# A change to a kernel

A Trainium2 kernel in Tile. Each change is traced through the code before it is run; then its result is given, and at the end why.

## The inputs

From the reference program:

~~~python
D_MODEL = 1024
BATCH = 1
SEQ = 512
DEPTH = 2
GRID_W = 64
ROPE_THETA = 10000.0
Q_BLOCK = 128
NORM_EPS = 1e-6
BRANCH = D_MODEL // 2
D_MIX = 4 * BRANCH
SSM_HEAD = 64
SSM_HEADS = BRANCH // SSM_HEAD
SSM_GROUPS = 2
SSM_STATE = 128
SSM_CHUNK = 128
D_CONV = 5
SSM_CONV_CH = BRANCH + 2 * SSM_GROUPS * SSM_STATE
RWKV_HEAD = 64
RWKV_HEADS = BRANCH // RWKV_HEAD
RWKV_RANK = 64
RWKV_SHIFT_CH = 3 * BRANCH + 2 * RWKV_RANK
RWKV_GN_EPS = 64e-5
DIFF_HEADS = 4
DIFF_HEAD = BRANCH // (2 * DIFF_HEADS)
GQA_HEAD = 128
GQA_Q_HEADS = BRANCH // GQA_HEAD
GQA_KV_HEADS = 2
PROJ_SIZES = (
    BRANCH, SSM_CONV_CH, 2 * SSM_HEADS,
    RWKV_SHIFT_CH, BRANCH,
    BRANCH, BRANCH, BRANCH, BRANCH,
    BRANCH, GQA_KV_HEADS * GQA_HEAD, GQA_KV_HEADS * GQA_HEAD, BRANCH,
)
D_IN_PROJ = sum(PROJ_SIZES)
kernel_name = "hymba_style_bidir_ssd_rwkv7_diffattn_axialgqa"
_first_inputs = setup_inputs
_narrow_inputs = setup_inputs
~~~

The reference program's inputs, by name, type and shape:

~~~text
x: float32 [1, 512, 1024]
pre_norm_w: float32 [2, 1024]
post_norm_w: float32 [2, 1024]
w_in: float32 [2, 1024, 7312]
w_out: float32 [2, 2048, 1024]
conv_w: float32 [2, 5, 1024]
conv_b: float32 [2, 1024]
ssm_a_log: float32 [2, 2, 8]
ssm_dt_bias: float32 [2, 2, 8]
ssm_d: float32 [2, 8]
ssm_norm_w: float32 [2, 512]
rwkv_mu: float32 [2, 2, 1664]
rwkv_w0: float32 [2, 2, 512]
rwkv_w2: float32 [2, 2, 64, 512]
rwkv_a0: float32 [2, 512]
rwkv_a2: float32 [2, 64, 512]
rwkv_k_k: float32 [2, 512]
rwkv_k_a: float32 [2, 512]
rwkv_r_k: float32 [2, 8, 64]
rwkv_ln_w: float32 [2, 512]
rwkv_ln_b: float32 [2, 512]
diff_lambda: float32 [2, 4, 64]
diff_norm_w: float32 [2, 128]
gqa_q_norm_w: float32 [2, 128]
gqa_k_norm_w: float32 [2, 128]
~~~

## The kernel

This version passes the check below. Parts that the changes do not touch are left out, as marked.

~~~python
import math
from contextlib import ExitStack
import numpy as np
import concourse.bass as bass
import concourse.tile as tile
from concourse import mybir
from concourse._compat import with_exitstack
F32 = mybir.dt.float32
F32R = mybir.dt.float32r
AF = mybir.ActivationFunctionType
ALU = mybir.AluOpType
AX = mybir.AxisListType.X
PSUM = bass.MemoryType.PSUM
DRAM = bass.MemoryType.DRAM
DEPTH = 2
L = 512
D = 1024
EPS = 1e-6
GN_EPS = 64e-5
# ... lines 20 to 29 stand in the diff
F_S3 = 0.92
# ... lines 31 to 36 stand in the diff
END = 0.98
C_ID = 0
C_RMASK = 128
C_RST64 = 256
C_ONE = C_RST64 + 128
C_ZERO = C_ONE + 1
C_GNEPS = C_ONE + 3
C_RNB = C_ONE + 4
C_KN = C_ONE + 5
# ... lines 46 to 52 stand in the diff
C_CEN = C_ROT + 576
C_MEAN = C_CEN + 128
C_E = C_MEAN + 128
C_ALL = C_E + 32
V_MUF, V_MUB, V_W0, V_A0, V_KK, V_KA, V_RK, V_LNW, V_LNB, V_CW, V_CB = 0, 13, 26, 34, 38, 42, 46, 50, 54, 58, 98
# ... lines 58 to 60 left out
def trunk(ctx: ExitStack, tc: tile.TileContext, x_in, win, wwd, wdt, wout, w2a, cols, rows, sscal, consts, out, dbg=None,
          depth=DEPTH):
    nc = tc.nc
    V, G, S, PE, SY = nc.vector, nc.gpsimd, nc.scalar, nc.tensor, nc.sync
    def mm(o, lhsT, rhs, start, stop, skip=False):
        PE.matmul(o, lhsT, rhs, start=start, stop=stop, skip_group_check=skip)
    ctx0 = ExitStack()
    cpool = ctx.enter_context(tc.tile_pool(name="const", bufs=1))
    lpool = ctx.enter_context(tc.tile_pool(name="layer", bufs=1))
    hpool = ctx.enter_context(tc.tile_pool(name="hT", bufs=1))
# ... lines 71 to 75 left out
    npool = ctx0.enter_context(tc.tile_pool(name="np", bufs=2))
    xts = []
    def load_x(tt):
        xts.append(npool.tile([128, D], F32, tag="xt", name="xt", bufs=4))
        SY.dma_start(out=xts[tt], in_=x_in[tt * 128:tt * 128 + 128, :])
    load_x(0)
    cst = cpool.tile([128, C_N], F32, name="cst")
    SY.dma_start(out=cst, in_=consts[:, 0:C_N])
    ident = cst[:, C_ID:C_ID + 128]
    rmask = cst[:, C_RMASK:C_RMASK + 128]
# ... lines 86 to 91 stand in the diff
    cen2, mean2, selE = cr[:, 0:128], cr[:, 128:256], cr[:, 256:272]
    x_dram = dpool.tile([L, D], F32, name="x_dram")
    y_dram = [dpool.tile([128, L], F32, name=f"y_dram{n}") for n in range(12)]
    def tap(name, ap, dst=None):
        if dbg is not None and name in dbg:
            SY.dma_start(out=dbg[name] if dst is None else dst(dbg[name]), in_=ap)
    def rstd(pool, ss, n, inv, eps, mul=None, tag="rstd"):
        v = pool.tile([128, n], F32, tag=tag + "v", name=tag + "v")
        V.tensor_scalar(v, ss, inv, eps, op0=ALU.mult, op1=ALU.add)
        r = pool.tile([128, n], F32, tag=tag + "r", name=tag + "r")
        G.tensor_tensor(r, v, nhalf[:, 0:n], op=ALU.pow)
# ... lines 103 to 107 left out
    def load_w(src, n=512):
        wf = wpool.tile([128, n], F32, tag="wf", name="wf", bufs=3)
        SY.dma_start(out=wf, in_=src)
        return wf
    def split_w(src, pool=wpool, n=""):
        wf = load_w(src)
        hi = pool.tile([128, 512], F32R, tag="whi" + n, name="whi", bufs=1 if n else 4)
        lo = pool.tile([128, 512], F32R, tag="wlo" + n, name="wlo", bufs=1 if n else 4)
        S.activation(hi, wf, AF.Copy)
        G.tensor_tensor(lo, wf, hi.bitcast(F32), op=ALU.subtract)
        return hi, lo
    hT = {}
# ... lines 120 to 122 left out
        S.activation(sq, xt, AF.Square, accum_out=ss)
# ... lines 124 to 151 left out
    def proj_cm(i, g, ps, consume):
        banks = [ps.tile([128, L], F32, tag="pj", name="pjc") for _ in range(2)]
        for kq in range(4):
            hi, lo = split_w(win[i, g, :, kq * 512:(kq + 1) * 512])
            for c in range(2):
                for k in range(2):
                    kk = kq * 2 + k
                    sl = slice(k * 256 + c * 128, k * 256 + c * 128 + 128)
# ... lines 160 to 165 left out
    def low_rank(pw, ws, tt):
# ... lines 167 to 169 left out
        for k in range(8):
            hi, lo = ws[k // 4]
            sl = slice((k % 4) * 128, (k % 4) * 128 + 128)
# ... lines 173 to 175 left out
    def proj_early(i, g, ps, consume):
        ws = [split_w(win[i, g, :, kq * 512:(kq + 1) * 512]) for kq in range(4)]
        for tt in range(4):
            tk = slice(tt * 128, tt * 128 + 128)
            if tt % 2 == 0:
                bank = ps.tile([128, 2, 256], F32, tag="pj", name="pje")
            for kk in range(8):
                hi, lo = ws[kk // 2]
                sl = slice((kk % 2) * 256, (kk % 2) * 256 + 256)
# ... lines 185 to 191 left out
    def proj_tm(i, g, ps, consume):
        banks = [ps.tile([128, 2, 256], F32, tag="pj", name="pjt") for _ in range(2)]
        for kq in range(4):
            hi, lo = split_w(win[i, g, :, kq * 512:(kq + 1) * 512])
            for b in range(2):
                for t in range(2):
                    tk = slice((2 * b + t) * 128, (2 * b + t) * 128 + 128)
                    for k in range(2):
                        kk = kq * 2 + k
                        sl = slice(k * 256, k * 256 + 256)
                        o = banks[b][:, t, :]
                        mm(o, hT["hi"][:, kk, tk], hi[:, sl], kk == 0 and t == 0, False, True)
                        mm(o, hT["lo"][:, kk, tk], hi[:, sl], False, False, True)
                        mm(o, hT["hi"][:, kk, tk], lo[:, sl], False, kk == 7 and t == 1, True)
                if kq == 3:
                    consume(b, banks[b])
            yield 2.6 if kq == 3 else -2.6
    def rwkv(i, lay, pw, ps, rp, fill):
        c, dv = lay["cols"], lay["dv"]
        def lerp(raw, n, d, dst):
            t = rp.tile([128, L], F32, tag="tmp", name="lt", bufs=3)
            S.activation(t, raw[:, 1:513], AF.Identity, scale=dv[:, 13 * d + n:13 * d + n + 1])
            mu = c[:, V_MUF + 13 * d + n:V_MUF + 13 * d + n + 1]
            if d == 0:
                V.scalar_tensor_tensor(dst, raw[:, 0:512], mu, t, op0=ALU.mult, op1=ALU.add)
            else:
                V.scalar_tensor_tensor(dst[:, ::-1], raw[:, 2:514], mu, t, op0=ALU.mult, op1=ALU.add)
        def raw_tile(psum):
            raw = rp.tile([128, 514], F32, tag="raw", name="raw", bufs=3)
            G.memset(raw[:, 0:1], 0.0)
            G.memset(raw[:, 513:514], 0.0)
            S.activation(raw[:, 1:513], psum, AF.Copy)
            return raw
        raw = raw_tile(pw)
        low = [rp.tile([128, L], F32, tag=f"low{d}", name=f"low{d}") for d in range(2)]
# ... lines 227 to 229 left out
        fill(F_B0)
        def block_mm(o, m, src):
            hi = rp.tile([128, L], F32R, tag="bh", name="bh")
            lo = rp.tile([128, L], F32R, tag="bl", name="bl")
            S.activation(hi, src, AF.Copy)
# ... lines 235 to 241 stand in the diff
            def take(cc, bank):
                rw["rk"[cc]] = raw_tile(bank)
            yield from proj_cm(i, 2 * j, ps, take)
        def project_vg(j):
            rw = raws[j]
            def take(cc, bank):
                if cc == 0:
                    rw["v"] = raw_tile(bank)
                else:
                    g2 = rp.tile([128, L], F32, tag="gate", name="gate", bufs=2)
                    S.activation(g2, bank, AF.Tanh, scale=0.5)
                    V.scalar_tensor_tensor(g2, g2, 1.0, bank, op0=ALU.add, op1=ALU.mult)
                    rw["g"] = g2
            yield from proj_cm(i, 2 * j + 1, ps, take)
        sts = {}
        def prep(j):
            rw = raws[j]
            sts[j] = s = {"BK": [], "v": []}
# ... lines 260 to 266 stand in the diff
                return c[:, base + j:base + j + 1]
            def dcol(base):
                return dv[:, base + j:base + j + 1]
            tm = lambda nm, tag="tmp", bufs=3: rp.tile([128, L], F32, tag=tag, name=nm, bufs=bufs)
            v3 = lambda t: t.rearrange("p (c t) -> p c t", c=8)
            for d in range(2):
                r, k = [tm(f"l{nm}", f"l{nm}", 1) for nm in "rk"]
                lerp(rw["k"], 4 + j, d, k)
                sq = tm("sqk")
                S.activation(sq, k, AF.Square, scale=col(V_KK))
# ... lines 277 to 282 left out
                S.activation(thw, p1, AF.Tanh, scale=0.5, bias=dv[:, 26 + 4 * d + j:27 + 4 * d + j])
                V.tensor_scalar(thw, thw, 1.0, None, op0=ALU.add)
# ... lines 285 to 288 left out
                for n in range(0, L, 128):
                    V.tensor_tensor_scan(cs[:, n:n + 128], cst[:, C_RST64:C_RST64 + 128], thw[:, n:n + 128], 0.0,
                                         op0=ALU.mult, op1=ALU.add)
                rn = tm("rn", "kkn", 1)
                S.activation(rn, p3, AF.Relu, bias=cst[:, C_KN:C_KN + 1])
# ... lines 294 to 297 left out
                S.activation(tha, p2, AF.Tanh, scale=0.5, bias=dv[:, 34 + j:35 + j])
                lam = rp.tile([128, 8, 65], F32, tag="lam", name="lam")
                G.memset(lam[:, :, 0:1], 1.0)
                S.activation(lam[:, :, 1:65], v3(cs), AF.Exp, scale=-0.5 * CDEC)
                il = rp.tile([128, 8, 64], F32, tag="il", name="il")
                S.activation(il, v3(cs), AF.Exp, scale=0.5 * CDEC)
                G.tensor_scalar(lamC[:, d, :].unsqueeze(2), lam[:, :, 64:65], one, zero, op0=ALU.mult, op1=ALU.add)
                yield
                S.activation(rn, rn, AF.Ln, scale=float(2 ** 26), bias=cst[:, C_KN + 1:C_KN + 2])
                S.activation(rn, rn, AF.Exp, scale=-0.5, bias=cst[:, C_RNB:C_RNB + 1])
                yield
                kkn = rn
# ... lines 310 to 327 stand in the diff
                v = tm("lv", "lv", 2)
                lerp(rw["v"], 8 + j, d, v)
                s["v"].append(v)
                if d == 1 and j < 3:
                    fill.push(project_rk(j + 1))
                rk = tm("rk")
                V.scalar_tensor_tensor(rk, r, col(V_RK), kp, op0=ALU.mult, op1=ALU.mult)
                p4 = ps.tile([128, L], F32, tag="g", name="p4")
                block_mm(p4, mean2, rk)
                yield
                if d == 0:
                    V.scalar_tensor_tensor(bon, p4, 64.0, v, op0=ALU.mult, op1=ALU.mult)
                else:
                    bb = tm("bb")
# ... lines 342 to 464 stand in the diff
            pc = ps.tile([128, L], F32, tag="g", name="pc")
            block_mm(pc, cen2, ys)
            yield
            sqc = rp.tile([128, L], F32, tag="tmp", name="sqc", bufs=3)
            S.activation(sqc, pc, AF.Square)
# ... lines 470 to 472 left out
            rs = rp.tile([128, L], F32, tag="tmp", name="rs", bufs=3)
            S.activation(rs, pv, AF.Ln, bias=cst[:, C_GNEPS:C_GNEPS + 1])
            S.activation(rs, rs, AF.Exp, scale=-0.5)
            V.tensor_tensor(rs, pc, rs, op=ALU.mult)
            yield
            S.activation(rs, rs, AF.Identity, scale=col(V_LNW), bias=col(V_LNB))
            G.tensor_tensor(rs, rs, sts[j]["bon"], op=ALU.add)
            V.scalar_tensor_tensor(rs, rs, 0.5, raws[j]["g"], op0=ALU.mult, op1=ALU.mult)
            SY.dma_start(out=y_dram[j], in_=rs)
            tap("yb", rs, lambda a: a[:, j * 128:j * 128 + 128].rearrange("t c -> c t"))
            yield
        class Ahead:
            def __init__(self):
                self.gens = []
            def __call__(self, n=1):
                for _ in range(n):
                    while self.gens and next(self.gens[0], self) is self:
                        self.gens.pop(0)
            def finish(self):
                while self.gens:
                    self()
        ahead = Ahead()
        fill.push(project_rk(0))
        fill.finish()
        ahead.gens = [prep(0)]
        while ahead.gens:
# ... lines 499 to 560 stand in the diff
    def ssd(i, lay, ps, sp, op, yA, fill, more):
        c, ssc = lay["cols"], lay["ssc"]
        rws = load_row(i, R_SSM, 520, sp, "srow")
        rst = sp.tile([64, L], F32, tag="of", name="rst", bufs=2)
        SY.dma_start(out=rst, in_=consts[0:64, C_RST128:C_RST128 + 512])
# ... lines 566 to 569 left out
        for h, tag in enumerate(("whi", "wlo")):
            w = wpool.tile([128, 512], F32R, tag=tag, name=tag, bufs=4).rearrange("p (k a n) -> p k a n", k=4, a=2)
            S.activation(w[:, :, 0, :], wf[:, h], AF.Copy)
            G.tensor_tensor(w[:, :, 1, :], wf[:, h], w.bitcast(F32)[:, :, 0, :], op=ALU.subtract)
            ws.append(w.rearrange("p k a n -> p k (a n)"))
        fill.settle()
        pd = ps.tile([128, L], F32, tag="pj", name="pjd")
        for k in range(8):
            mm(pd, ws[k // 4][:, k % 4, :], hT["hi"][:, k, :], k == 0, False)
            mm(pd, ws[k // 4][:, k % 4, :], hT["lo"][:, k, :], False, k == 7)
        st = lambda nm, tag: sp.tile([64, L], F32, tag=tag, name=nm, bufs=1 if tag == "y" else 2)
        xb, e, u, ln, dt = st("xb", "ar"), st("se", "ar"), st("su", "mt"), st("sl", "mt"), st("sdt", "y")
        V.tensor_scalar(xb, pd[64:128, :], ssc[:, 1:2], None, op0=ALU.add)
        V.tensor_tensor(xb, xb, pd[0:64, :], op=ALU.add)
        V.scalar_tensor_tensor(e, xb, -1.0, xb, op0=ALU.mult, op1=ALU.min)
        S.activation(e, e, AF.Exp)
        V.tensor_scalar(u, e, 1.0, None, op0=ALU.add)
        S.activation(ln, u, AF.Ln)
        V.scalar_tensor_tensor(u, u, -1.0, e, op0=ALU.add, op1=ALU.subtract)
        V.tensor_tensor(ln, ln, u, op=ALU.subtract)
        V.scalar_tensor_tensor(dt, xb, 0.0, ln, op0=ALU.max, op1=ALU.add)
# ... lines 591 to 601 left out
        V.tensor_scalar(dt, dt, 0.125, None, op0=ALU.mult)
# ... lines 603 to 610 left out
        V.tensor_tensor(dec, dec, dt, op=ALU.mult)
        colT = sp.tile([128, 3, 4, 64], F32, tag="colT", name="colT")
        for n, src in enumerate((ac, dt, dec)):
# ... lines 614 to 662 left out
        for g in range(2):
# ... lines 664 to 670 left out
            for h in range(4):
                ex = []
                for d in range(2):
# ... lines 674 to 678 left out
                    ar = sp.tile([128, 4, 128], F32, tag="ar", name="ar", bufs=2)
# ... lines 680 to 702 left out
            for step in range(3):
                stp = ps.tile([128, 2, 256], F32, tag="g", name="stp")
                for d in range(2):
                    ch = step if d == 0 else 3 - step
# ... lines 707 to 727 left out
                of = sp.tile([128, 2, 256], F32, tag="of", name="of", bufs=2)
# ... lines 729 to 752 left out
    def softmax_rows(sc, ap):
        nm = ap.tile([128, 1], F32, tag="nm", name="nm", bufs=4)
        V.tensor_reduce(nm, sc, axis=AX, op=ALU.max, negate=True)
        p = ap.tile([128, L], F32, tag="p", name="p", bufs=2)
        sm = ap.tile([128, 1], F32, tag="sm", name="sm", bufs=4)
        S.activation(p, sc, AF.Exp, bias=nm, accum_out=sm)
# ... lines 759 to 761 left out
    def gate(i, g, ys, ps, ap):
        def take(b, bank):
            th = ap.tile([128, 2, 256], F32, tag="rt", name="gth", bufs=2)
# ... lines 765 to 770 left out
    def pT_av(p, va, qb, ps, ap):
        pt = ps.tile([128, 4, 128], F32, tag="g", name="ptp")
        for kt in range(4):
# ... lines 774 to 777 left out
        for kt in range(4):
            mm(ob, ptS[:, kt, :], va[:, kt, :], kt == 0, kt == 3)
        return ob
    def to_chan(qr, n, scale, ps, ap, parts=False):
        pt = ps.tile([128, 4, 128], F32, tag="g", name="pqt")
        for tt in range(4):
            PE.transpose(pt[:, tt, :], qr[:, tt, n * 128:n * 128 + 128], ident)
        if parts:
            pt = pt.rearrange("p a b -> p (a b)")
# ... lines 787 to 793 left out
    def rotate(x, cos, sin, shape, ap):
        m = x.shape[1]
        view = lambda a: a.rearrange("p (a b) t -> p a b t", a=shape[0]) if len(shape) == 2 else a
# ... lines 797 to 805 left out
    def attention(i, rws, rot, ps, ap):
# ... lines 807 to 811 left out
        V.tensor_reduce(le, lt, axis=AX, op=ALU.add)
# ... lines 813 to 817 left out
        vs, qs, qT, ys = {}, {}, {}, {}
        def head(n):
            ys[n] = ap.tile([128, 4, 128], F32, tag="y", name="y", bufs=3)
# ... lines 821 to 901 left out
        def gqa_attend(u):
            for h in range(2):
                y = head(2 * u - 4 + h)
                for qb in range(4):
                    sc = ps.tile([128, L], F32, tag="g", name="sc")
                    mm(sc, qT[u][h][:, qb * 128:qb * 128 + 128], qT[u][2], True, True)
                    p, r, _ = softmax_rows(sc, ap)
# ... lines 909 to 919 left out
        def weave(work, *loads):
            spent = {0: 0.0, 1: 0.0}
            gens = [work, (x for g in loads for x in g)]
# ... lines 923 to 950 left out
    class Filler:
        def __init__(self, *gens):
            self.gens, self.credit, self.whole, self.scale = list(gens), 0.0, True, 1.0
        def step(self):
            try:
                cost = next(self.gens[0])
                self.credit -= abs(cost)
                self.whole = cost >= 0
            except StopIteration:
                self.gens.pop(0)
                self.whole = True
# ... lines 962 to 972 left out
        def finish(self):
            while len(self.gens) >= self.mark:
                self.step()
# ... lines 976 to 979 left out
        def __init__(self, pool, bufs, names={}, other=None):
            self.pool, self.bufs, self.names, self.other = pool, bufs, names, other
        def tile(self, shape, dt, tag, name):
            tag = self.names.get(tag, tag)
            if tag not in self.bufs:
                return self.other.tile(shape, dt, tag, name)
            return self.pool.tile(shape, dt, tag=tag, name=name, bufs=self.bufs[tag])
# ... lines 987 to 993 left out
    psc = ctx.enter_context(tc.tile_pool(name="ps", bufs=1, space=PSUM, reuse_waits="tile"))
    ps = Bank(psc, {"pj": 2, "g": 2, "ga": 1})
    pa = Bank(psc, ps.bufs, {"g": "ga"})
    hT["hi"] = hpool.tile([128, 8, L], F32R, tag="hhi", name="hhi")
    hT["lo"] = hpool.tile([128, 8, L], F32R, tag="hlo", name="hlo")
    ws = [split_w(wwd[0, :, n * 512:n * 512 + 512], npool, str(n)) for n in range(2)]
    pw = ps.tile([128, L], F32, tag="pj", name="pjw")
# ... lines 1001 to 1005 left out
    for i in range(depth):
# ... lines 1007 to 1013 left out
        fill = Filler(attention(i, rws, rot, pa, ap))
        with tc.tile_pool(name="psr", bufs=1, space=PSUM, reuse_waits="tile") as psr, \
                tc.tile_pool(name="rw", bufs=1, reuse_waits="tile") as rp:
# ... lines 1017 to 1020 left out
        psm = left.enter_context(tc.tile_pool(name="psm", bufs=1, space=PSUM, reuse_waits="tile"))
        op = left.enter_context(tc.tile_pool(name="op", bufs=1, reuse_waits="tile"))
        pm = Bank(psm, {"mix": 3})
# ... lines 1024 to 1030 left out
        def split_y(kt, pool):
# ... lines 1032 to 1035 left out
            if 4 <= kt < 8:
                src = y
            else:
                src = ps.tile([128, L], F32, "pj", "ytr")
# ... lines 1040 to 1048 left out
        def split_wout(kt, hf, pool=wpool, n=""):
# ... lines 1050 to 1072 left out
        with tc.tile_pool(name="sd", bufs=1, reuse_waits="tile") as sp:
            ssd(i, lay, ps, sp, op, yA, fill, [turn(), accumulate(0, range(4, 16), None, start=True)])
            fill.drain()
        post = load_row(i, R_POST, D, op, "post")
        with tc.tile_pool(name="fin", bufs=2, reuse_waits="tile") as fp:
# ... lines 1078 to 1093 left out
            if not last:
                hT["hi"] = hpool.tile([128, 8, L], F32R, tag="hhi", name="hhi")
                hT["lo"] = hpool.tile([128, 8, L], F32R, tag="hlo", name="hlo")
                pw = ps.tile([128, L], F32, tag="pj", name="pjw")
            ws = [split_wout(kt, 1, fp, str(kt)) for kt in rest]
            wl = []
            def finish(tt):
                square(tt, 1)
                xt = fp.tile([128, D], F32, tag="xt", name="xt")
                SY.dma_start(out=xt, in_=x_src[tt * 128:tt * 128 + 128, :])
                s1 = fp.tile([128, 1], F32, tag="ms1", name="ms1")
                V.tensor_tensor(s1, ss[:, tt, 0:1], ss[:, tt, 1:2], op=ALU.add)
                r = rstd(fp, s1, 1, 1.0 / D, EPS, tag="po")
                t1 = fp.tile([128, D], F32, tag="t1", name="t1")
                V.scalar_tensor_tensor(t1[:, 512:], mix[1][tt], r[:, 0:1], post[:, 512:], op0=ALU.mult, op1=ALU.mult)
                V.scalar_tensor_tensor(t1[:, 0:512], m0[:, tt, :], r[:, 0:1], xt[:, 0:512], op0=ALU.mult, op1=ALU.add)
                G.tensor_tensor(t1[:, 512:], t1[:, 512:], xt[:, 512:], op=ALU.add)
                for hf in range(2):
                    cs = slice(hf * 512, hf * 512 + 512)
                    SY.dma_start(out=x_dst[tt * 128:tt * 128 + 128, cs], in_=t1[:, cs])
                if not last:
                    pre_norm(t1, tt, nl, fp, ps, "g")
                    if not wl:
                        wl.extend(split_w(wwd[i + 1, :, n * 512:n * 512 + 512], fp, str(n)) for n in range(2))
                    low_rank(pw, wl, tt)
            for tt in range(4 + N_LAG):
                if tt < 4:
                    for kt in rest:
                        add_to(mix[1][tt], kt, tt, ws[kt - rest[0]], False, kt == 15)
                if tt >= N_LAG:
                    finish(tt - N_LAG)
        right.close()
        left.close()
        if not last:
            lay = nl
def _consts():
    c = np.zeros((128, C_ALL), np.float32)
    p = np.arange(128)
    c[:, C_ID:C_ID + 128] = np.eye(128)
    blk = (p[:, None] // 64 == p[None, :] // 64).astype(np.float32)
    c[:, C_CEN:C_CEN + 128] = np.eye(128) - blk / 64
    c[:, C_MEAN:C_MEAN + 128] = blk / 64
    s, t = p % 64, p % 64
    strict = (s[:, None] < t[None, :])
    incl = (s[:, None] <= t[None, :])
    m = np.where(p[None, :] < 64, strict, incl).astype(np.float32)
    c[:, C_RMASK:C_RMASK + 128] = m
# ... lines 1141 to 1146 stand in the diff
    c[:, C_RST64:C_RST64 + 128] = (n[:128] % 64 != 0)
    c[:, C_RST128:C_RST128 + 512] = (n % 128 != 0)
    inv = (np.float32(10000.0) ** (-np.arange(32, dtype=np.float32) / np.float32(32))).astype(np.float32)
    pos = n.astype(np.float32)
    def tables(ps):
        a = (ps[:, None] * inv[None, :]).astype(np.float32)
        co, si = np.cos(a), np.sin(a)
# ... lines 1154 to 1156 left out
    rc, rs = tables((n // 64).astype(np.float32))
    cc, cs = tables((p % 64).astype(np.float32))
    c[:, C_ROT:C_CEN] = np.concatenate([lay(co), lay(si), lay(rc), lay(rs), cc, cs], 1)
# ... lines 1160 to 1169 left out
def _group_columns():
# ... lines 1171 to 1175 left out
    for j in range(4):
        gs.append(r(ru + 128 * j, 128) + r(ru + 512 + 128 * j, 128))
# ... lines 1178 to 1192 left out
def _arrays(inp):
# ... lines 1194 to 1207 left out
    for j in range(4):
        sl = slice(j * 128, j * 128 + 128)
# ... lines 1210 to 1227 left out
def kernel(**inputs):
# ... lines 1229 to 1232 left out
    args = [nc.dram_tensor(f"in_{k}_dram", v.shape, F32, kind="ExternalInput").ap() for k, v in arrays.items()]
    args.append(nc.dram_tensor("out_0_dram", (L, D), F32, kind="ExternalOutput").ap())
# ... lines 1235 to 1238 left out
~~~

## The check

Each version is built for the chip and then run in the instruction-level simulator with its race detector on. The run must end, and the outputs must be finite and agree with the reference within bounds. A version can fail by a data race, a semaphore race, a deadlock, NaN or inf, wrong values, a read of memory that it has not written, or a refusal by the build. The simulator fills memory that was never written with NaN and refuses most reads of bytes that still belong to an earlier tile. Tile gives a tile its slot at its first write; tiles of one tag take their slots in the order in which the code first writes them, while other ready work may be reordered; a deadlock over slots is found when the kernel is built. The race detector takes semaphore waits and drains, with what follows from them, as order. Queue order serves between TensorE's matmuls and transposes, except in the row-tile case below; on another engine it does not order a compute instruction's write after an earlier compute instruction's read, whatever the distance. It also counts as data races, when nothing orders them, two engines on one PSUM bank and 32-partition quadrant, reads included; two matmuls from different row tiles of one tiling mode into one bank and quadrant; and two Pool instructions in which different Q7 cores both read or both write the same 16 partitions, the cores being counted from each operand's start partition. A wait on an engine's compute instruction covers its earlier compute instructions. Most reads of SBUF or PSUM bytes last written under another tensor's name are refused, padding included.

## Change 1, to the kernel above

~~~diff
--- before.py
+++ after.py
@@ -20,10 +20,9 @@
 CDEC = math.exp(-0.5)
 LN2 = math.log(2.0)
 F_P0 = 0.92
-F_SV = 0.7
-F_BU = 0.8
-F_CH = 2.3
-F_C3 = 3.0
+F_SV = 2.0
+F_MG = 2.5
+F_CH = 3.5
 F_GN = 19.48
 F_S1 = 0.54
 F_S2 = 0.67
@@ -31,6 +30,7 @@
 F_S4 = 1.0
 F_S5 = 2.2
 RATIO = 0.93
+C_LAG = 5
 F_B0 = 10.3
 N_RS = 5
 N_LAG = 1
@@ -46,7 +46,8 @@
 C_NHALF = C_ONE + 7
 C_NOM = C_NHALF + 16
 C_TH = C_NOM + 64
-C_N = C_TH + 2
+C_I64 = C_TH + 2
+C_N = C_I64 + 64
 C_MNEG = C_N
 C_RST128 = C_N + 256
 C_ROT = C_N + 768
@@ -86,6 +87,7 @@
     one = cst[:, C_ONE:C_ONE + 1]
     zero = cst[:, C_ZERO:C_ZERO + 1]
     nomask = cst[:, C_NOM:C_NOM + 64]
+    id64 = cst[:, C_I64:C_I64 + 64]
     th = [cst[:, C_TH + n:C_TH + n + 1] for n in range(2)]
     nhalf = cst[:, C_NHALF:C_NHALF + 16]
     cr = cpool.tile([128, 288], F32R, name="cr")
@@ -235,7 +237,7 @@
             G.tensor_tensor(lo, src, hi.bitcast(F32), op=ALU.subtract)
             mm(o, m, hi, True, False)
             mm(o, m, lo, False, True)
-        AR = rp.tile([128, 4, 2, 8, 64], F32, tag="AR", name="AR")
+        AR = rp.tile([128, 3, 2, 8, 64], F32, tag="AR", name="AR")
         raws = {}
         def project_rk(j):
             raws[j] = rw = {}
@@ -260,7 +262,7 @@
             fill.push(project_vg(j))
             w2 = rp.tile([128, 256], F32, tag="w2", name="w2")
             SY.dma_start(out=w2, in_=w2a[i, j])
-            s["a"], s["r"] = Aa, Ar = AR[:, j % 2], AR[:, 2 + j % 2]
+            s["a"], s["r"] = Aa, Ar = AR[:, 0], AR[:, 1 + j % 2]
             s["lamC"] = lamC = rp.tile([128, 2, 8], F32, tag="lamC", name="lamC", bufs=2)
             s["bon"] = bon = rp.tile([128, L], F32, tag="bon", name="bon", bufs=2)
             def col(base):
@@ -310,18 +312,18 @@
                 V.scalar_tensor_tensor(kkn, k, col(V_KK), rn, op0=ALU.mult, op1=ALU.mult)
                 V.tensor_tensor(Ar[:, d], v3(r), lam[:, :, 1:65], op=ALU.mult)
                 yield
-                BK = rp.tile([128, 8, 2, 64], F32, tag="BK", name="BK", bufs=2)
+                BK = rp.tile([128, 2, 8, 64], F32, tag="BK", name="BK", bufs=2)
                 s["BK"].append(BK)
                 ka = tm("ka")
                 S.activation(ka, tha, AF.Identity, scale=dcol(38), bias=dcol(42))
                 kp = k
                 V.tensor_tensor(kp, ka, k, op=ALU.mult)
-                G.tensor_tensor(BK[:, :, 1, :], v3(kp), il, op=ALU.mult)
+                G.tensor_tensor(BK[:, 1], v3(kp), il, op=ALU.mult)
                 yield
                 V.tensor_tensor(Aa[:, d], v3(kkn), lam[:, :, 0:64], op=ALU.mult)
                 b1 = tm("b1")
                 V.scalar_tensor_tensor(b1, tha, 1.0, kkn, op0=ALU.add, op1=ALU.mult)
-                V.scalar_tensor_tensor(BK[:, :, 0, :], v3(b1), -0.5, il, op0=ALU.mult, op1=ALU.mult)
+                V.scalar_tensor_tensor(BK[:, 0], v3(b1), -0.5, il, op0=ALU.mult, op1=ALU.mult)
                 yield
                 if d == 0:
                     fill.finish()
@@ -342,123 +344,52 @@
                     V.scalar_tensor_tensor(bb, p4, 64.0, v, op0=ALU.mult, op1=ALU.mult)
                     G.tensor_tensor(bon, bon, bb[:, ::-1], op=ALU.add)
                 yield
-        AT = [rp.tile([128, 2, 8, 2, 64], F32, tag=f"AT{n}", name=f"AT{n}") for n in range(2)]
-        BT = rp.tile([128, 2, 8, 64], F32, tag="BT", name="BT")
+        AT = [rp.tile([128, 2, 2, 4, 2, 64], F32, tag=f"AT{n}", name=f"AT{n}") for n in range(2)]
+        VT = rp.tile([128, 2, 2, 4, 64], F32, tag="VT", name="VT")
         half = [slice(0, 64), slice(64, 128)]
         quad = [(slice(32 * q, 32 * q + 32), slice(32 * (q % 2), 32 * (q % 2) + 32)) for q in range(4)]
-        unit = lambda t, q: t[quad[q][0], :, :, quad[q][1]].rearrange("p d c (h t) -> p t h (d c)", h=2)
-        both = [(cc, e) for cc in range(8) for e in range(2)]
-        bank = lambda nm: ps.tile([128, 8, 64], F32, tag="g", name=nm)
-        clear = lambda o: mm(o, cr[:, 272:273].to_broadcast([128, 128]), hT["hi"][:, 0, :], True, True)
+        each = [(cp, e, p) for cp in range(4) for e in range(2) for p in range(2)]
+        every = [(d, cp, e, p) for d in range(2) for cp, e, p in each]
+        ba, br = AT[0][:, :, :, :, 0, :], AT[0][:, :, :, :, 1, :]
+        ka, kr = AT[1][:, :, :, :, 0, :], AT[1][:, :, :, :, 1, :]
+        def banks(tags, shape, nm):
+            return [ps.tile(shape, F32, tag=t, name=nm) for t in tags]
+        G2, C2 = ("g", "g"), ("ch0", "ch1")
+        zeros = cr[:, 272:273].to_broadcast([128, 128])
+        nought = lambda o, start: mm(o, zeros, hT["hi"][:, 0, 0:o.shape[-1]], start, True, not start)
         rev = lambda d, cc: slice((7 * d + (1 - 2 * d) * cc) * 64, (7 * d + (1 - 2 * d) * cc) * 64 + 64)
-        def products(j, m):
-            ar = AR[:, j % 2:j % 2 + 3:2]
-            to = AT[(j + m) % 2]
+        tokens = lambda nm, tag: rp.tile([128, 2, 2, 4, 64], F32, tag=tag, name=nm, bufs=1)
+        flat = lambda t: t.rearrange("p d c t -> p (d c) t")
+        def products(j, m, tags=G2):
+            ar = AR[:, 0:2 + j % 2:1 + j % 2]
             for d in range(2):
                 BK = sts[j]["BK"][d]
-                for c0 in (0, 4):
-                    pa = ps.tile([128, 4, 128], F32, tag="g", name="pa")
-                    for cc in range(4):
-                        for e in range(2):
-                            mm(pa[half[e], cc, :].rearrange("p (a t) -> p a t", a=2), BK[half[e], c0 + cc, m, :],
-                               ar[half[e], :, d, c0 + cc, :], True, True)
-                    V.tensor_tensor(to[:, d, c0:c0 + 4].rearrange("p c a t -> p c (a t)"), pa,
+                pa = banks(tags, [128, 4, 128], "pa")
+                for cp, e, p in each:
+                    mm(pa[e][half[p], cp, :].rearrange("p (a t) -> p a t", a=2), BK[half[e], m, 2 * cp + p, :],
+                       ar[half[e], :, d, 2 * cp + p, :], True, True)
+                for e in range(2):
+                    V.tensor_tensor(AT[m][:, e, d].rearrange("p c a t -> p c (a t)"), pa[e],
                                     rmask.unsqueeze(1).to_broadcast([128, 4, 128]), op=ALU.mult)
-                    yield
-        def turned(src, to, d):
-            pt = bank("pt")
-            for cc, e in both:
-                mm(pt[half[e], cc, :], src(cc)[half[e]], ident[half[e], half[e]], True, True)
-            S.activation(to[:, d], pt, AF.Copy)
-        def solve(j):
-            yield from products(j, 0)
+                yield
+        def turned(src, nm):
+            pt = ps.tile([128, 4, 128], F32, tag="g", name=nm)
+            for cp in range(4):
+                PE.transpose(pt[:, cp, :], src[:, cp * 128:cp * 128 + 128], ident)
+            return pt.rearrange("p c (e k) -> p e c k", e=2)
+        chans = lambda t: t.rearrange("p c t -> p (c t)")
+        def by_tokens(j):
             s = sts[j]
-            ba = AT[j % 2][:, :, :, 0, :]
-            sv = rp.tile([128, 1024], F32, tag="sv", name="sv", bufs=1)
-            As = sv[:, 0:512].rearrange("p (t s) -> p t s", t=16)
-            As2 = sv[:, 512:768].rearrange("p (t s) -> p t s", t=16)
-            Ti = sv[:, 768:1024].rearrange("p (t s) -> p t s", t=16)
-            DT = rp.tile([128, 2, 8, 64], F32, tag="dt", name="DT", bufs=1)
-            DN = rp.tile([128, 2, 8, 64], F32, tag="dn", name="DN", bufs=2)
-            s["TT"] = DN
-            close = DT[:, 0].rearrange("p c t -> p (c t)")
-            G.memset(DN, 0.0)
-            thu = lambda t, q: t[quad[q][0]].rearrange("p (t h u) -> p t h u", t=16, h=2)
-            for q in range(4):
-                S.activation(thu(close, q), unit(ba, q), AF.Copy)
-            yield
-            V.transpose(out=sv[:, 0:512], in_=close)
-            V.scalar_tensor_tensor(As2, As[:, :, 0:16], th[0], As[:, :, 16:32], op0=ALU.mult, op1=ALU.add)
-            G.memset(sv[:, 768:1024], 0.0)
-            G.memset(sv[:, 768:1024:17], 1.0)
-            G.memset(DT, 0.0)
-            bam = AT[j % 2].rearrange("p d c a t -> p (d c) a t")[:, :, 0, :]
-            G.tensor_tensor(bam, bam, nomask.unsqueeze(1).to_broadcast([128, 16, 64]), op=ALU.mult)
-            yield
-            for jj in range(15):
-                n = 15 - jj
-                ot = rp.tile([128, 64], F32, tag="ot", name="ot", bufs=1)
-                o3 = ot[:, 0:n * (jj + 1)].rearrange("p (a b) -> p a b", a=n)
-                V.tensor_tensor(o3, As2[:, jj + 1:16, jj:jj + 1].to_broadcast([128, n, jj + 1]),
-                                Ti[:, jj:jj + 1, 0:jj + 1].to_broadcast([128, n, jj + 1]), op=ALU.mult)
-                V.tensor_tensor(Ti[:, jj + 1:16, 0:jj + 1], Ti[:, jj + 1:16, 0:jj + 1], o3, op=ALU.add)
-                yield
-            Dx = sv[:, 0:512].rearrange("p (t h s) -> p t h s", t=16, h=2)
-            for h in range(2):
-                V.tensor_scalar(Dx[:, :, h, :], Ti, th[h], None, op0=ALU.mult)
-            for to, view in ((DN, "p t h s -> p s h t"), (DT, None)):
-                close = sv[:, 512:1024]
-                V.transpose(out=close.rearrange("p (t h s) -> p t h s", t=16, h=2), in_=Dx.rearrange(view) if view else Dx)
-                for q in range(4):
-                    S.activation(unit(to, q), thu(close, q), AF.Copy)
-                yield
-            Mp = rp.tile([128, 2, 8, 64], F32, tag="sv", name="Mp", bufs=1)
+            yield from products(j, 1)
+            s["KT"], s["A"] = tokens("KT", "kt"), tokens("A", "ta")
             for d in range(2):
-                pm = bank("pm")
-                for cc, e in both:
-                    mm(pm[half[e], cc, :], ba[half[e], d, cc, :], DN[half[e], d, cc, :], True, True)
-                S.activation(Mp[:, d], pm, AF.Copy)
-            yield
-            for n in range(3):
-                for d in range(2):
-                    ph = bank("ph")
-                    for cc, e in both:
-                        mm(ph[half[e], cc, :], Mp[half[e], d, cc, :], (DN if n else DT)[half[e], d, cc, :], True, True)
-                    V.tensor_tensor(DN[:, d], ph, DT[:, d], op=ALU.add)
-                yield
-            s["V"] = rp.tile([128, 2, 8, 64], F32, tag="sv", name="VT", bufs=1)
-            s["K"] = rp.tile([128, 2, 8, 64], F32, tag="dt", name="KT", bufs=1)
-            for d in range(2):
-                turned(lambda cc: s["v"][d][:, cc * 64:cc * 64 + 64], s["V"], d)
-                yield
-                turned(lambda cc: s["BK"][d][:, cc, 1, :], s["K"], d)
-                yield
-        def bulk(j):
-            s = sts[j]
-            VT, KT, ba, ka = s["V"], s["K"], AT[j % 2][:, :, :, 0, :], AT[1 - j % 2]
-            yield from products(j, 1)
-            for d in range(2):
-                px = bank("px")
-                for cc, e in both:
-                    mm(px[half[e], cc, :], ka[half[e], d, cc, 0, :], VT[half[e], d, cc, :], True, True)
-                S.activation(ba[:, d], px, AF.Copy)
-                yield
-            for d in range(2):
-                turned(lambda cc: s["BK"][d][:, cc, 0, :], BT, d)
-                yield
-            s["KV"] = KV = rp.tile([128, 2, 8, 64], F32, tag="kv", name="KV", bufs=1)
-            for d in range(2):
-                pk = bank("pk")
-                for cc, e in both[:14]:
-                    mm(pk[half[e], cc, :], KT[half[e], d, cc, :], VT[half[e], d, cc, :], True, True)
-                V.tensor_tensor(KV[:, d, 0:7], pk[:, 0:7, :], s["lamC"][:, d, 0:7].unsqueeze(2).to_broadcast([128, 7, 64]),
-                                op=ALU.mult)
-                yield
-            s["yb"] = yb = ps.tile([128, L], F32, tag="yb", name="yb")
-            clear(yb)
-            for d in range(2):
-                for cc, e in both:
-                    mm(yb[half[e], rev(d, cc)], VT[half[e], d, cc, :], ka[half[e], d, cc, 1, ::1 - 2 * d], False, True, True)
+                S.activation(VT[:, :, d], turned(s["v"][d], "pv5"), AF.Copy)
+                S.activation(s["KT"][:, :, d], turned(chans(s["BK"][d][:, 1]), "pk5"), AF.Copy)
+                yield
+                pt = turned(chans(s["a"][:, d]), "pa5")
+                S.activation(s["A"][:, 0, d], pt[:, 0], AF.Copy)
+                for p in range(2):
+                    S.activation(s["A"][half[1 - p], 1, d], pt[half[p], 1], AF.Copy)
                 yield
         def norm(j, ys):
             col = lambda base: c[:, base + j:base + j + 1]
@@ -499,62 +430,163 @@
             ahead()
             fill(F_P0)
         fill.credit = 0.0
-        fill.scale = END * 299.5 / (30 * F_SV + 48 * F_BU + 72 * F_CH + 24 * F_C3 + F_GN)
-        for _ in solve(0):
-            fill(F_SV)
+        fill.scale = END * 299.5 / (4 * (15 * F_SV + 9 * F_MG + 7 * F_CH) + F_GN)
+        for _ in products(0, 0):
+            pass
         ys = None
         for j in range(4):
-            for _ in bulk(j):
-                fill(F_BU)
-            Aa, Ar, lamC, TT, KV, yb = (sts[j][n] for n in ("a", "r", "lamC", "TT", "KV", "yb"))
-            ba, br = AT[j % 2][:, :, :, 0, :], AT[j % 2][:, :, :, 1, :]
+            s = sts[j]
+            Ar, lamC = s["r"], s["lamC"]
+            ahead.gens = [by_tokens(j)]
             if j:
                 ahead.gens.append(norm(j - 1, ys))
             if j < 3:
                 fill.finish()
-                ahead.gens += [prep(j + 1), solve(j + 1)]
-            def step(n):
-                ahead(2 + (n == 0))
-                fill(F_CH if j < 3 else F_C3)
-            St = [None, None]
-            for cc in range(8):
-                bks = [ps.tile([128, 8, 64], F32, tag=f"ch{d}", name=f"bk{d}") for d in range(2)]
+                ahead.gens.append(prep(j + 1))
+            def step(n, us):
+                ahead(n)
+                fill(us)
+            unit = lambda t, q: t[quad[q][0], :, :, :, quad[q][1]].rearrange("p e d c (h t) -> p t h (e d c)", h=2)
+            thu = lambda t, q: t[quad[q][0]].rearrange("p (t h u) -> p t h u", t=16, h=2)
+            sv = rp.tile([128, 1024], F32, tag="sv", name="sv", bufs=1)
+            As = sv[:, 0:512].rearrange("p (t s) -> p t s", t=16)
+            As2 = sv[:, 512:768].rearrange("p (t s) -> p t s", t=16)
+            Ti = sv[:, 768:1024].rearrange("p (t s) -> p t s", t=16)
+            DT, DN = tokens("DT", "dt"), tokens("DN", "dn")
+            close = DT[:, 0].rearrange("p d c t -> p (d c t)")
+            G.memset(DN, 0.0)
+            G.memset(sv[:, 768:1024], 0.0)
+            G.memset(sv[:, 768:1024:17], 1.0)
+            for q in range(4):
+                S.activation(thu(close, q), unit(ba, q), AF.Copy)
+            V.transpose(out=sv[:, 0:512], in_=close)
+            V.scalar_tensor_tensor(As2, As[:, :, 0:16], th[0], As[:, :, 16:32], op0=ALU.mult, op1=ALU.add)
+            G.memset(DT, 0.0)
+            bam = AT[0].rearrange("p e d c a t -> p (e d c) a t")[:, :, 0, :]
+            G.tensor_tensor(bam, bam, nomask.unsqueeze(1).to_broadcast([128, 16, 64]), op=ALU.mult)
+            for jj in range(15):
+                step(1, F_SV)
+                n = 15 - jj
+                ot = rp.tile([128, 64], F32, tag="ot", name="ot", bufs=1)
+                o3 = ot[:, 0:n * (jj + 1)].rearrange("p (a b) -> p a b", a=n)
+                V.tensor_tensor(o3, As2[:, jj + 1:16, jj:jj + 1].to_broadcast([128, n, jj + 1]),
+                                Ti[:, jj:jj + 1, 0:jj + 1].to_broadcast([128, n, jj + 1]), op=ALU.mult)
+                V.tensor_tensor(Ti[:, jj + 1:16, 0:jj + 1], Ti[:, jj + 1:16, 0:jj + 1], o3, op=ALU.add)
+            Dx = sv[:, 0:512].rearrange("p (t h s) -> p t h s", t=16, h=2)
+            for h in range(2):
+                V.tensor_scalar(Dx[:, :, h, :], Ti, th[h], None, op0=ALU.mult)
+            close = sv[:, 512:1024]
+            V.transpose(out=close.rearrange("p (t h s) -> p t h s", t=16, h=2), in_=Dx.rearrange("p t h s -> p s h t"))
+            for q in range(4):
+                S.activation(unit(DN, q), thu(close, q), AF.Copy)
+            V.transpose(out=close, in_=sv[:, 0:512])
+            for q in range(4):
+                for e in range(2):
+                    S.activation(unit(DT, (q + 2 * e) % 4)[:, :, :, 8 * e:8 * e + 8], thu(close, q)[:, :, :, 8 * e:8 * e + 8],
+                                 AF.Copy)
+            step(1, F_MG)
+            Mp = tokens("Mp", "sv")
+            pm = banks(G2, [128, 8, 64], "pm")
+            for d, cp, e, p in every:
+                mm(pm[e][half[p ^ e], 4 * d + cp, :], ba[half[p], e, d, cp, :], DN[half[p], e, d, cp, :], True, True)
+            S.activation(flat(Mp[:, 0]), pm[0], AF.Copy)
+            V.tensor_copy(flat(Mp[:, 1]), pm[1])
+            for d in range(2):
+                S.activation(ba[:, :, d], turned(chans(s["BK"][d][:, 0]), "pb5"), AF.Copy)
+            step(1, F_MG)
+            for n in range(3):
+                ph = banks(C2, [128, 8, 64], "ph")
+                for e in range(2):
+                    for d in range(2):
+                        for cp in range(4):
+                            for p in range(2):
+                                mm(ph[e][half[p], 4 * d + cp, :], Mp[half[p], e, d, cp, :],
+                                   (DN if n else DT)[half[p], e, d, cp, :], True, True)
+                    V.tensor_tensor(flat(DN[:, e]), ph[e], flat(DT[:, e]), op=ALU.add)
+                step(1, F_MG)
+            TT, KT, A = DN, s["KT"], s["A"]
+            X0 = tokens("X0", "sv")
+            px = banks(G2, [128, 8, 64], "px")
+            for d, cp, e, p in every:
+                mm(px[e][half[p ^ e], 4 * d + cp, :], ka[half[p], e, d, cp, :], VT[half[p], e, d, cp, :], True, True)
+            S.activation(flat(X0[:, 0]), px[0], AF.Copy)
+            V.tensor_copy(flat(X0[:, 1]), px[1])
+            step(1, F_MG)
+            U0 = tokens("U0", "dt")
+            pu = banks(C2, [128, 8, 64], "pu")
+            for d, cp, e, p in every:
+                mm(pu[e][half[p], 4 * d + cp, :], TT[half[p ^ e], e, d, cp, :], X0[half[p ^ e], e, d, cp, :], True, True)
+            S.activation(flat(U0[:, 0]), pu[0], AF.Copy)
+            V.tensor_copy(flat(U0[:, 1]), pu[1])
+            pw = banks(G2, [128, 8, 64], "pw")
+            for d, cp, e, p in every:
+                mm(pw[e][half[p], 4 * d + cp, :], TT[half[p ^ e], e, d, cp, :], A[half[p ^ e], e, d, cp, :], True, True)
+            step(1, F_MG)
+            Q = rp.tile([128, 2, 8, 64], F32, tag="sv", name="Q", bufs=1)
+            pq = banks(C2, [128, 8, 64], "pq")
+            for n, (d, cp, e, p) in enumerate(every):
+                mm(pq[p][half[e], 4 * d + cp, :], KT[half[p], e, d, cp, :], VT[half[p], e, d, cp, :], n < 4, False, True)
+            for d, cp, e, p in every:
+                mm(pq[p][half[e], 4 * d + cp, :], ba[half[p], e, d, cp, :], U0[half[p], e, d, cp, :], False, True, True)
+            for p in range(2):
+                V.tensor_tensor(Q[:, :, p::2], pq[p].rearrange("p (d c) v -> p d c v", d=2),
+                                lamC[:, :, p::2].unsqueeze(3).to_broadcast([128, 2, 4, 64]), op=ALU.mult)
+            W = tokens("W", "kt")
+            S.activation(flat(W[:, 0]), pw[0], AF.Copy)
+            V.tensor_copy(flat(W[:, 1]), pw[1])
+            step(1, F_MG)
+            P = rp.tile([128, 2, 8, 64], F32, tag="dn", name="P", bufs=1)
+            R = rp.tile([128, 2, 8, 64], F32, tag="ta", name="R", bufs=1)
+            for d in range(2):
+                pp = banks(C2 if d else G2, [128, 4, 128], "pp")
+                for cp, e, p in each:
+                    mm(pp[p][half[e], cp, :].rearrange("p (a t) -> p a t", a=2), W[half[p], e, d, cp, :],
+                       AT[0][half[p], e, d, cp, :, :], True, True)
+                for p in range(2):
+                    V.tensor_tensor(P[:, d, p::2, :], pp[p][:, :, 0:64], id64.unsqueeze(1).to_broadcast([128, 4, 64]),
+                                    op=ALU.add)
+                    V.tensor_tensor(R[:, d, p::2, :], pp[p][:, :, 64:128], Ar[:, d, p::2, :], op=ALU.add)
+            step(1, F_MG)
+            Y0 = rp.tile([128, 2, 4, 64], F32, tag="kt", name="Y0", bufs=1)
+            py = banks(G2, [128, 4, 64], "py")
+            for b in range(2):
+                nought(py[b].rearrange("p c t -> p (c t)"), True)
+            for d in range(2):
+                if d:
+                    for b in range(2):
+                        nought(py[b].rearrange("p c t -> p (c t)"), False)
+                for lhs, rhs in ((VT, kr), (U0, br)):
+                    for cp, e, p in each:
+                        mm(py[p ^ d][half[e], 3 - cp if d else cp, :], lhs[half[p], e, d, cp, :],
+                           rhs[half[p], e, d, cp, ::1 - 2 * d], False, True, True)
+            for b in range(2):
+                S.activation(Y0[:, b], py[b], AF.Copy)
+            yb = ps.tile([128, L], F32, tag="yb", name="yb")
+            nought(yb, True)
+            St = [Q[:, d, 0, :] for d in range(2)]
+            for cc in range(1, 8):
+                if cc == C_LAG:
+                    ahead.finish()
+                    if j < 3:
+                        ahead.gens = [products(j + 1, 0)]
+                Sn = [None, None]
                 for d in range(2):
-                    if cc:
+                    if cc < 7:
+                        bk = ps.tile([128, 8, 64], F32, tag=f"ch{d}", name=f"bk{d}")
                         for e in range(2):
-                            mm(bks[d][half[e], 0, :], Aa[half[e], d, cc, :], St[d][half[e], :], True, True)
-                step(0)
-                for d in range(2):
-                    Xs = ba[:, d, 0, :]
-                    if cc:
-                        Xs = rp.tile([128, 64], F32, tag=f"Xs{d}", name=f"Xs{d}", bufs=1)
-                        V.tensor_tensor(Xs, bks[d][:, 0, :], ba[:, d, cc, :], op=ALU.add)
+                            mm(bk[half[e], 0, :], P[half[e], d, cc, :], St[d][half[e]], True, True)
+                        Sn[d] = rp.tile([128, 64], F32, tag=f"S{d}", name=f"S{d}", bufs=2)
+                        V.scalar_tensor_tensor(Sn[d], bk[:, 0, :], lamC[:, d, cc:cc + 1], Q[:, d, cc, :],
+                                               op0=ALU.mult, op1=ALU.add)
                     for e in range(2):
-                        mm(bks[d][half[e], 1, :], TT[half[e], d, cc, :], Xs[half[e]], True, True)
-                step(1)
-                for d in range(2):
-                    Us = rp.tile([128, 64], F32, tag=f"Us{d}", name=f"Us{d}", bufs=1)
-                    V.tensor_copy(Us, bks[d][:, 1, :])
-                    if cc < 7:
-                        for e in range(2):
-                            mm(bks[d][half[e], 2, :], BT[half[e], d, cc, :], Us[half[e]], True, True)
-                        Sl = KV[:, d, 0, :]
-                        if cc:
-                            Sl = rp.tile([128, 64], F32, tag=f"Sl{d}", name=f"Sl{d}", bufs=1)
-                            V.scalar_tensor_tensor(Sl, St[d], lamC[:, d, cc:cc + 1], KV[:, d, cc, :],
-                                                   op0=ALU.mult, op1=ALU.add)
-                        Sn = rp.tile([128, 64], F32, tag=f"S{d}", name=f"S{d}", bufs=2)
-                        V.scalar_tensor_tensor(Sn, bks[d][:, 2, :], lamC[:, d, cc:cc + 1], Sl, op0=ALU.mult, op1=ALU.add)
-                    for e in range(2):
-                        if cc:
-                            mm(yb[half[e], rev(d, cc)], St[d][half[e], :], Ar[half[e], d, cc, ::1 - 2 * d], False, True, True)
-                        mm(yb[half[e], rev(d, cc)], Us[half[e]], br[half[e], d, cc, ::1 - 2 * d], False, True, True)
-                    if cc < 7:
-                        St[d] = Sn
-                step(2)
+                        mm(yb[half[e], rev(d, cc)], St[d][half[e]], R[half[e], d, cc, ::1 - 2 * d], False, True, True)
+                St = Sn
+                step(2, F_CH)
             ahead.finish()
             ys = rp.tile([128, L], F32, tag="tmp", name="ys", bufs=3)
-            S.activation(ys, yb, AF.Copy)
+            for b in range(2):
+                sl = lambda t: t.rearrange("p (c b t) -> p c b t", c=4, b=2)[:, :, b, :]
+                V.tensor_tensor(sl(ys), sl(yb), Y0[:, b], op=ALU.add)
         for _ in norm(3, ys):
             fill(F_GN / 4)
         fill.scale = 1.0
@@ -1141,6 +1173,7 @@
     c[:, C_NOM:C_NOM + 64] = (s[:, None] // 16 < np.arange(64)[None, :] // 16)
     for n in range(2):
         c[:, C_TH + n] = (p % 32 // 16 == n)
+    c[:, C_I64:C_I64 + 64] = (s[:, None] == np.arange(64)[None, :])
     c[:, C_MNEG:C_MNEG + 128] = np.where(p[:, None] <= p[None, :], 0.0, -1e30)
     c[:, C_MNEG + 128:C_MNEG + 256] = np.where(p[:, None] >= p[None, :], 0.0, -1e30)
     n = np.arange(512)
~~~

### Trace

1. The hunks, in order.
 - Constants: pacing numbers, `C_LAG = 5`; `C_I64` adds 64 columns to `cst`, and `C_N` moves by 64.
 - `id64` is a view of `cst`. `AR` goes from 4 to 3 blocks (one `a`, two `r`). `BK` becomes `[128, 2, 8, 64]`, still `bufs=2`.
 - `AT` is `[p, e, d, cp, a, t]`; `VT` replaces `BT`; `products` and `turned` are rewritten and `by_tokens` is new; `solve` and `bulk` go.
 - The head loop now does the solve inline, builds `W`, `P`, `Q`, `R`, `Y0`, and runs a chain of 7 steps. Tags: sv, dt, dn, kt, ta; PSUM: g, ch0, ch1, yb.
 - `_consts` fills `C_I64`.

2. Constants. `C_MNEG = C_N` follows the new `C_N`, and `consts[:, 0:C_N]` loads `C_I64`. The fill is `s == arange(64)` with s = p % 64, which is a 64-identity in each half. It is written before `id64` is read.

3. Space. `AR` −4 KiB, `BT` −4, `VT` +4, `KV` −4, dn from two to one −4, kt +4, ta +4, with the small `Xs`, `Us`, `Sl` tiles gone. SBUF shrinks. PSUM adds no new tag: the names g, ch0, ch1 and yb all stood before.

4. Row tiles: do two 64-row tiles write one bank half?
 - `products`: bank e, operands at `half[e]`; one row tile per bank.
 - `pm`, `px`: bank e, output `half[p ^ e]`, row p; each bank half has one row.
 - `pu`, `pw`: bank e, output half p, row p^e; again one.
 - `ph`: row p to half p. `pq`, `pp`: bank p, row p. `bk`, `yb`: row e to half e.
 - `py` is the exception: `py[p ^ d]` takes row b into bank b for d=0 and row 1−b for d=1. Between them stands `nought(..., False)`, a 128-row matmul over all 256 columns and all four quadrants. It is in another tiling mode and uses every row, so queue order holds on both sides of it.
 Reuse of a slot passes through a ScalarE or VectorE evacuation.

5. Accumulation bits. In `pq`, `n < 4` covers d=0, cp=0 and all (e, p): one start per bank and half. Later columns find clear bits and overwrite; the `ba`/`U0` pass then adds. The Trainium skill's PSUM page gives exactly this idiom of `first_mm` only on the first matmul of a bank and quadrant. `py` and `yb` begin with a start over the whole tile used, so all later adds land on zero. Chunk 0 columns of `yb`, never added for one direction, start as zeros and not NaN.

6. Layouts with the swap for e=1. DN is first unswapped (`unit(DN, q)`), used in `pm` with `ba[half[p]]`. `Mp[:, 1]` comes out in half p^1. DT for e=1 is written to quad (q+2)%4, whose column slice is the same because (q+2)%2 = q%2. So `ph` multiplies like chunks, and TT ends at `half[p^e]`. X0 is in the same place, and A is written `half[1 - p], 1, d`. `U0` and `W` return to half p, where KT, VT, `ba` and `br` stand. The u index is (e d c), so `8 * e:8 * e + 8` selects e correctly.

7. Algebra. W = T·A, U0 = T·x. P[k,k'] = I + WᵀB, and `P` as lhsT gives S + Bᵀ(W S); times `lamC` plus Q, where Q = lamC·(KᵀV + BᵀU0). This equals the removed recurrence. R = Wᵀbr + Ar, and Y0 = VT·kr + U0·br. For d=1, chunk 7−(2cp+p) = 2(3−cp)+(1−p): bank p^1, column 3−cp, as written. `ys` joins bank b at chunk 2c+b. Start state is `Q[:, d, 0, :]`, loop from cc=1; at cc=7 no new state is needed. `ba` holds B only after `pm` has read the masked products, and `pp` reads both halves of `AT[0]` later.

8. Single `Aa`. Its readers for head j are `products(j, 0)`, `products(j, 1)` and the `pa5` transposes, all ahead of `prep(j + 1)` in code. `products(j+1, 0)` uses blocks 0 and 1 + j'%2: slice 0:2:1 for even, 0:3:2 for odd. Right.

9. Is all of `by_tokens` issued before its tiles are read? It has 2 + 4 = 6 yields; 20 calls precede the first use of VT, KT or A. Closed by `step(1, F_SV)` in the 15-trip loop.

10. Single-buffer tags. sv: sv, Mp, X0, Q. dt: DT, U0. dn: DN, P. kt: KT, W, Y0. ta: A, R. Each later tile is written after the last reader of its predecessor in code: W after `pq` (last reader of KT), P after `pw`, Y0 after `pp`. `pw` holds both g banks across a `step`; its release needs W, which needs only `pq` on ch0/ch1, so no g tile of `prep` is in that chain.

11. `BK`, two slots: the `pb5` transposes read `BK(j)[:, 0]` in the main body after 16 ahead calls. For j=0 there is no `norm`, so `prep(1)` gets calls 7 to 16, ten of them, and writes its first BK before `pb5` in code. Does that close a circle? That write waits for `pb5`. `pb5` needs a g bank, and g tiles keep code order. In `prep`, p4 depends on `rk`, from r and kp, not on BK; `b1` pins one of three tmp slots, leaving two for `lt` and `rk`. So d=0 does not circle. Were d=1 begun, its `lk` would wait on the blocked BK write, and a g tile behind it would deadlock.

12. Does call ten reach d=1? Seven yields per direction are printed; lines 277–282, 285–288 and 294–297 are left out. With three more it stops at the end of d=0. The budget of 15 + 9 + 8 = 32 calls before `C_LAG`, less 6 and about 4 for `norm`, suggests about ten or more per direction. Not proved. For later heads `norm` delays `prep`, and the second BK is far off.

13. Engine legality. VectorE ops take at most one PSUM input (`yb` with SBUF `Y0`, `pp` with `id64`). GpSimd touches only SBUF. ScalarE moves across halves start at partitions 0, 32, 64, 96. `pw` shadows the argument only after `raw_tile(pw)`.

14. Weighing: layouts, banks, bits and slots agree. The riskiest new accesses are the `pb5` read of `BK` after `prep(1)` has begun, closed for d=0 by p4's independence of BK, and `py`'s change of row tile, closed by the second `nought`. The remaining threat is a slot deadlock at j=0. The forecast is a pass.

Verdict before the run: it passes the check (chance of passing: 70 in 100).

### Result

The version failed with a data race.

~~~text
PsumBankConflict: PSUM bank conflict (core 0): PE WRITE(py_1990) and the earlier PE WRITE(py_1990) both use PSUM bank 3, partitions 0-31, and nothing orders them: the earlier instruction is PE instruction #1081 and engine PE is only synchronized with PE instructions through #1044. PSUM collision: two Tensor Engine matmuls from different row tiles (stationary operands at SBUF partitions 64 and 0, tiling mode 64x64) write the same PSUM bank quadrant (partitions 0-63 and 0-63) without ordering. The PE array runs different row tiles of one tiling mode concurrently; on trn2 this is NRT error 1004 (PSUM_COLLISION) at 4 or more fp32 columns per matmul and silently wrong sums at 1-2 columns.
Prior Instruction I-2022 :  PE Matmult out=[dt.float32@py_1990_set+192:[[256, 64], [1, 64]]] in=[dt.float32@AT0_434_set+131520:[[2048, 64], [1, 64]], dt.float32@U0_1687_set+65728:[[1024, 64], [1, 64]]] start_tensor_calc=False stop_tensor_calc=True tile_size=(64, 64) tile_position=(64, 0) 
Current Instruction I-2027 :  PE Matmult out=[dt.float32@py_1990_set+192:[[256, 64], [1, 64]]] in=[dt.float32@AT1_435_set+639:[[2048, 64], [-1, 64]], dt.float32@VT_436_set+256:[[1024, 64], [1, 64]]] start_tensor_calc=False stop_tensor_calc=True tile_size=(64, 64) tile_position=(0, 0) 
~~~

## Trying a fix

The message names two TensorE writes to `py_1990`, bank 3, partitions 0-63, in 64x64 tiles. The earlier reads `AT0` and `U0` at row 64: d=0, p=1, cp=3. The current one reads `AT1` and `VT` at row 0: d=1, p=0. `py[p ^ d]` sends both to `py[1]`, and both output columns start at +192. PE is synchronized only through #1044, before #1081. The second `nought`, which step 4 trusted, is a TensorE matmul without a wait, so under this check it orders neither row tile after the other. The setting line is `mm(py[p ^ d][half[e], ...`. A repair must keep each bank to one row tile. Indexing by p and giving each direction its own columns fills exactly two banks; the directions then join after evacuation. The other printed banks keep one row per half.

~~~diff
--- before.py
+++ after.py
@@ -549,17 +549,16 @@
             step(1, F_MG)
             Y0 = rp.tile([128, 2, 4, 64], F32, tag="kt", name="Y0", bufs=1)
-            py = banks(G2, [128, 4, 64], "py")
+            py = banks(G2, [128, 2, 4, 64], "py")
             for b in range(2):
-                nought(py[b].rearrange("p c t -> p (c t)"), True)
+                nought(py[b].rearrange("p d c t -> p (d c t)"), True)
             for d in range(2):
-                if d:
-                    for b in range(2):
-                        nought(py[b].rearrange("p c t -> p (c t)"), False)
                 for lhs, rhs in ((VT, kr), (U0, br)):
                     for cp, e, p in each:
-                        mm(py[p ^ d][half[e], 3 - cp if d else cp, :], lhs[half[p], e, d, cp, :],
+                        mm(py[p][half[e], d, 3 - cp if d else cp, :], lhs[half[p], e, d, cp, :],
                            rhs[half[p], e, d, cp, ::1 - 2 * d], False, True, True)
             for b in range(2):
-                S.activation(Y0[:, b], py[b], AF.Copy)
+                S.activation(Y0[:, b], py[b][:, 0], AF.Copy)
+            for b in range(2):
+                V.tensor_tensor(Y0[:, b], py[1 - b][:, 1], Y0[:, b], op=ALU.add)
             yb = ps.tile([128, L], F32, tag="yb", name="yb")
             nought(yb, True)
~~~

Bank p now receives only row tile p after its opening 128-row `nought`, the same pattern that `yb` uses. Each tile holds 2 x 4 x 64 = 512 fp32 values, one full bank, and no tag or slot is added. `Y0[:, b]` gets direction 0 from bank b and direction 1 from bank 1-b, with only one PSUM input per VectorE add. The risk left is a later fault in the chain or in values that the race hid; a pass is likely. Chance of passing: 84 in 100.

The patched version passed the check.

The run confirms that one row half per `py` bank satisfies the check; the patched version was not run on a chip. The patch cures the fault by placement, adding no wait. The sentence that a repair must keep each bank to one row tile was too strict: the rule goes by bank and quadrant, and a wait or drain between the two directions would also count as order. `yb` takes both row tiles in one bank, each in its own quadrants, so its pattern is the same as that of the patched `py` only quadrant by quadrant. It gives up accumulating both directions in one bank column, for two VectorE adds into `Y0`, and drops the second pair of `nought` matmuls. No run tested these hunks singly. The check reported no fault elsewhere.

## Why change 1 failed

The check's own rule decides: between two row tiles of one tiling mode on one bank and quadrant, only a wait or a drain counts as order. Before the change `yb` took row half e into `half[e]` only. On a chip the Trainium skill's PSUM page makes such collisions an error or wrong sums; whether the full-row matmuls between separate the pair is not settled: matmuls start and complete in program order, but matmuls of different row tiles can overlap within that order.

The trace in hindsight. Step 4 went wrong, though it found the exact place. It wrote that `nought(..., False)` "is in another tiling mode and uses every row, so queue order holds on both sides of it", and joined those two orders into one between the d=0 and d=1 matmuls. That join was assumed, and the PSUM page leaves synchronising row tiles to software. Step 14 repeated the claim as the line that closes the risk.

The deadlock suspected in steps 11 and 12 did not occur: the patched version keeps those lines, builds and passes. Step 12's division of 32 calls was no evidence either, since `ahead.finish()` at `C_LAG` drains whatever remains.

To carry over. When matmuls of one tiling mode may write one PSUM bank and quadrant from different row tiles, accumulating or not, as with `py[p ^ d]`, list the stationary start partition for each bank and quadrant over all passes, and count only a semaphore wait or a drain, not a full-array matmul in the queue, as order under this check.
